# A change to a kernel

A Trainium2 kernel in raw Bass. Each change is traced through the code before it is run; then its result is given, and at the end why.

## The inputs

From the reference program:

~~~python
D_MODEL = 1024
BATCH = 1
SEQ = 256
DEPTH = 1
DEC_BATCH = 8
DEC_SEQ = 4
PAST_LEN = 2048
PAGE_SIZE = 128
LRU_WIDTH = D_MODEL
LRU_HEADS = 16
LRU_HEAD_DIM = LRU_WIDTH // LRU_HEADS
CONV_WIDTH = 4
LRU_C = 8.0
POOL_WIDTH = D_MODEL
POOL_WINDOWS = (2, 4, 8, 16)
POOL_GROUPS = len(POOL_WINDOWS)
POOL_GROUP_DIM = POOL_WIDTH // POOL_GROUPS
POOL_BUF = max(POOL_WINDOWS) - 1
N_EXPERTS = 32
TOP_K = 4
D_EXPERT = D_MODEL
SWIGLU_LIMIT = 7.0
SWIGLU_ALPHA = 1.702
PLE_DIM = 256
EPS = 1e-6
IN_COLS = LRU_WIDTH + POOL_WIDTH + 2 * D_MODEL
kernel_name = "hybrid_rglru_pool_moe_decode_step"
~~~

The reference program's inputs, by name, type and shape:

~~~text
x_prompt: float32 [1, 256, 1024]
x_sample: float32 [8, 4, 1024]
p_prompt: float32 [1, 1, 256, 256]
p_sample: float32 [1, 8, 4, 256]
state_lru_h: float32 [1, 8, 1024]
state_conv: float32 [1, 8, 3, 1024]
state_pool: float32 [1, 8, 15, 1024]
g_mix: float32 [1, 1024]
w_in: float32 [1, 1024, 4096]
conv_w: float32 [1, 4, 1024]
conv_b: float32 [1, 1024]
w_rg_a: float32 [1, 16, 64, 64]
b_rg_a: float32 [1, 1024]
w_rg_x: float32 [1, 16, 64, 64]
b_rg_x: float32 [1, 1024]
lru_lambda: float32 [1, 1024]
pool_w: float32 [1, 4, 256, 256]
pool_scale: float32 [1, 1024]
w_proj_a: float32 [1, 1024, 1024]
w_proj_b: float32 [1, 1024, 1024]
w_out: float32 [1, 1024, 1024]
g_moe: float32 [1, 1024]
w_router: float32 [1, 1024, 32]
b_router: float32 [1, 32]
w_gate_up: float32 [1, 32, 1024, 2048]
b_gate_up: float32 [1, 32, 2048]
w_down: float32 [1, 32, 1024, 1024]
b_down: float32 [1, 32, 1024]
g_ple: float32 [1, 1024]
w_ple_gate: float32 [1, 1024, 1024]
w_ple: float32 [1, 256, 1024]
g_ple_post: float32 [1, 1024]
g_final: float32 [1024]
~~~

## The kernel

This version passes the check below. Parts that the changes do not touch are left out, as marked.

~~~python
from contextlib import ExitStack
import concourse.bass as bass
from concourse import mybir
ALU = mybir.AluOpType
ACT = mybir.ActivationFunctionType
AX = mybir.AxisListType
F32 = mybir.dt.float32
BF16 = mybir.dt.bfloat16
I32 = mybir.dt.int32
U32 = mybir.dt.uint32
P = 128
D = 1024
KC = D // P
# ... lines 14 to 26 left out
NE = 32
TOPK = 4
CAP = 64
PASSES = -(-NTOK // CAP)
NCH = NE * PASSES
LIMIT, ALPHA = 7.0, 1.702
# ... lines 33 to 35 left out
SLOTS = 8
FRONT = [("in", 0, 0), ("in", 2, 1), ("in", 4, 2), ("in", 1, 3), ("in", 3, 4), ("in", 5, 5),
# ... lines 38 to 40 left out
CHUNK = {("gate", 0): (0, 3, 0), ("gate", 1): (0, 3, 1), ("hT", 1): (0, 3, 2),
         ("up", 0): (1, 3, 0), ("up", 1): (1, 3, 1), ("out", 1): (1, 3, 2),
# ... lines 43 to 60 left out
GU_PIECES, PIECES = KC // 2, KC // 2 + 2
# ... lines 62 to 65 left out
BIAS_ROWS = BIAS_PARTS * NE
V_GMIX, V_CW, V_CB, V_BRA, V_BRX, V_LAM, V_PS, V_GMOE, V_GPLE = 0, 8, 40, 48, 56, 64, 72, 80, 88
NVEC = 96
# ... lines 69 to 74 left out
    return next((k for k in range(n) if k not in AHEAD and ring_turn(k) == at), None)
def tail_place(n):
    return MOE_SLOT[(n - EXTRAS) % SLOTS]
def front_pieces():
    uses, turn = [0] * SLOTS, {}
    for w, j, s in FRONT:
        turn[(w, j)] = (s, uses[s])
        uses[s] += 1
    return turn
def z_order():
# ... lines 85 to 90 stand in the diff
def pool_behind(n):
    return n // 6 - 1 if n % 6 == 1 and 6 < n < 30 else None
def plan_psum():
    turns, uses = {}, [0] * 8
    ring, at = [0, 1, 2, 7], [0]
    def take(name, bank=None):
        if bank is None:
            bank = ring[at[0] % 4]
            at[0] += 1
        turns[name] = (bank, uses[bank])
        uses[bank] += 1
    for c in range(KC - 1):
        take(("uT", c), [0, 1, 2, 7, 3, 4, 5][c])
    take("vec0", 6)
    take(("uT", KC - 1), 6)
# ... lines 106 to 109 left out
    for n, c in enumerate(order):
# ... lines 111 to 114 left out
        if gates_behind(n) is not None:
            for i in range(4):
                take(("gate", gates_behind(n), i), 3 + i)
        if pool_behind(n) is not None:
# ... lines 119 to 136 left out
    for i, name in enumerate(late):
        bank = 4 + (i % 4 if name != ("sum", 2) else 0)
        turns[name] = (bank, uses[bank] + 2 * LATE_QUAD * (2 if bank in B_X else 1) + late_uses[bank])
        late_uses[bank] += 1
    return turns, uses, late_uses
# ... lines 142 to 146 left out
    bank, uses, first = CHUNK[kind, s]
# ... lines 148 to 152 left out
def hybrid_layer(nc, x_prompt, x_sample, p_prompt, p_sample, state_lru_h, state_conv, state_pool,
# ... lines 154 to 158 left out
    turns, bank_uses, late_uses = plan_psum()
    ctx = ExitStack()
    with ctx:
        def sb(name, shape, dt=F32):
            return ctx.enter_context(nc.sbuf_tensor(name, shape, dt))
        def sem(name):
            return ctx.enter_context(nc.semaphore(name))
        ps = ctx.enter_context(nc.psum_tensor("ps", [P, 8, 512], F32))
        ring = sb("ring", [P, SLOTS, KC, 512])
# ... lines 168 to 170 left out
        uT, ya, yb, ga, gb = (work[:, i, :].rearrange("p (c t) -> p c t", c=KC) for i in range(5))
        ident = sb("ident", [P, P])
        before = sb("before", [P, P], BF16)
# ... lines 174 to 176 left out
        spare = ring[:, 6:8, :, :].rearrange("p s a b -> p (s a b)")
# ... lines 178 to 185 left out
        vec = sb("vec", [P, NVEC])
# ... lines 187 to 193 left out
        fold = sb("fold", [P, P])
# ... lines 195 to 226 left out
        raw_vec = work[:, 4, 0:P]
# ... lines 228 to 234 left out
        up = flat_w[:, 1536:2048]
# ... lines 236 to 265 left out
        x2T = ring[:, tail_place(4), :, 0:NTOK]
        y_tok = ring[:, tail_place(5), 0:6, :].rearrange("p a b -> p (a b)").rearrange("p (t d) -> p t d", t=TT)
        sig = ring[:, tail_place(6), 0:2, :]
        square_tail = ring[:, tail_place(7), 0:2, :].rearrange("p a b -> p (a b)")
        landed = [sem(f"ring_landed{s}") for s in range(SLOTS)]
        filled = [sem(f"psum_filled{b}") for b in range(8)]
        emptied = [sem(f"psum_emptied{b}") for b in range(8)]
        x_landed = [sem(f"x_landed{t}") for t in range(TT)]
        extra_landed = [sem(f"extra_landed{x}") for x in range(EXTRAS)]
        h_kept = sem("h_kept")
# ... lines 276 to 282 stand in the diff
        consts_set = sem("consts_set")
# ... lines 284 to 290 stand in the diff
        xc_ready = sem("xc_ready")
        decay_ready = sem("decay_ready")
        decay_gated = sem("decay_gated")
        square_ready = sem("square_ready")
        mult_ready = sem("mult_ready")
        h_scanned = sem("h_scanned")
        ya_ready = sem("ya_ready")
        mixed_ready = sem("mixed_ready")
        merged_ready = sem("merged_ready")
        x_back = sem("x_back")
# ... lines 301 to 323 left out
        fold_set = sem("fold_set")
# ... lines 325 to 348 left out
        def quarter(q):
            rows = ring[:, tail_place(q // 2), :, :].rearrange("p a b -> p (a b)").rearrange("p (k c) -> p k c", k=4)
            return rows[:, 2 * (q % 2):2 * (q % 2) + 2, :]
# ... lines 352 to 354 left out
        def whole_piece(q):
            return ring[:, MOE_SLOT[q], :, :].rearrange("p a b -> p (a b)")
        def place(Q, i, q):
            at = STREAM.index((i, q))
# ... lines 359 to 362 left out
        def extra_piece(Q, i, q):
            n = Q * QUAD_PIECES + STREAM.index((i, q)) if isinstance(Q, int) else None
# ... lines 365 to 367 left out
        def wait_expert_piece(eng, Q, i, q):
            extra = extra_piece(Q, i, q)
            if extra is not None:
# ... lines 371 to 375 left out
            rows = whole_piece(s)
            return [rows[:, D * k:D * k + D] for k in range(4)]
# ... lines 378 to 381 left out
        def wait_filled(eng, name):
            bank, turn = turns[name]
            eng.wait_ge(filled[bank], turn + 1)
            return bank
        def wait_read(eng, name):
            bank, turn = turns[name]
# ... lines 388 to 394 left out
        def chunk_filled(eng, kind, m, s):
            bank, turn = chunk_turn(kind, m, s)
            eng.wait_ge(filled[bank], turn + (bank_uses[bank] + 1))
            return bank
# ... lines 399 to 403 left out
        def sums_before(bank, m, late, final=False):
# ... lines 405 to 419 left out
            def __init__(self, eng, s):
                self.eng, self.s, self.n = eng, s, 0
            def __call__(self, ins):
                ins.then_inc(self.s, 1)
                self.n += 1
                return self.n
            def need(self, n):
                self.eng.wait_ge(self.s, n)
            def link(self, ins):
                self.need(self(ins))
# ... lines 430 to 436 stand in the diff
                    else v.rearrange("a k (c p) -> (a k c) p", p=P)
                eng.dma_start(raw_vec[at:at + rows.shape[0], :], rows).then_inc(vec_landed[part], 16)
        block = ctx.enter_context(nc.Block())
        @block.sync
        def _(sp):
            def piece(dst_slot, src):
                return sp.dma_start(ring[:, dst_slot, :, :], src.rearrange("(k p) c -> p k c", p=P))
            def front_piece_used(w, j):
                bank, turn = turns[last_product(w, j)]
                sp.wait_ge(filled[bank], turn + 1)
# ... lines 447 to 457 stand in the diff
                    for kind, wg in enumerate((w_rg_a, w_rg_x)):
                        heads = wg[0].rearrange("(c q) i j -> q i c j", q=2)
                        for q in range(2):
                            at = 64 * (q ^ kind)
                            sp.dma_start(gate_a[64 * q:64 * q + 64, :, at:at + 64], heads[q]) \
                                .then_inc(gates_landed, 16)
                    sp.wait_ge(hist_landed, 16 * 3)
                    sp.dma_start(poolw[:], pool_w[0].rearrange("g (k p) c -> p g k c", p=P)).then_inc(small_landed, 16)
                    sp.dma_start(wrouter[:], w_router[0].rearrange("(k p) e -> p k e", p=P)).then_inc(small_landed, 16)
                    sp.dma_start(brouter[:], b_router[0:1, :].partition_broadcast(P)).then_inc(small_landed, 16)
                if s in holder:
                    front_piece_used(*holder[s])
                piece(s, FRONT_IN[w][:, 512 * j:512 * j + 512]).then_inc(landed[s], 16)
# ... lines 471 to 473 left out
            def piece_used(i, q, quads):
                if q == GU_PIECES - 1 or q == PIECES - 1:
                    chunk_filled(sp, "up" if q < GU_PIECES else "out", quads * 2 + i // 2, i % 2)
                else:
                    sp.wait_ge(piece_used_up[q], quads * 4 + (i + 1))
# ... lines 479 to 482 left out
            def expert_piece(r, q, e):
# ... lines 484 to 488 left out
                sp.dma_start(whole_piece(r), src).then_inc(piece_landed[r], 16)
# ... lines 490 to 494 left out
            def piece_rows(n):
# ... lines 496 to 500 left out
                rows = 4 * P * (q - GU_PIECES)
                return w_down[0, e, rows:rows + 4 * P, :].rearrange("(p k) c -> p (k c)", k=4)
            def extra_rows(n, k, dst):
                sp.dma_start(dst, piece_rows(n)[:, D * k:D * k + dst.shape[1]]).then_inc(extra_landed[AHEAD[n]], 16)
            def extra_pieces():
                sp.wait_ge(bias_cast, BIAS_PARTS)
                sp.wait_ge(merged_ready, KC)
# ... lines 508 to 510 left out
                sp.wait_ge(h_kept, 1)
                extra_rows(SLOTS + 1, 0, flat_w[:, W:W + 2 * D])
            def extra_rest():
                sp.wait_ge(squares[1], TT + 1)
                extra_rows(SLOTS, 2, flat_u[:, 2 * D:3 * D])
                sp.wait_ge(comb_ready, 1)
# ... lines 517 to 529 left out
            wait_filled(sp, ("gate", 3, 3))
            wait_filled(sp, ("pool", PG - 1, 1))
            sp.wait_ge(h_scanned, PG)
            sp.wait_ge(mult_ready, PG)
            wait_read(sp, ("z", 15))
# ... lines 535 to 545 left out
            with sp.Fori(OPENING - 1, QUADS - 2) as quads:
                quad_pieces(quads, quads * 4 + 4)
            sp.wait_ge(passes_ready, 1)
            more = sp.value_load(passes_i[0:1, 1:2], min_val=0, max_val=PASSES - 1)
            with sp.If(more > 0):
                with sp.Fori(0, more) as c:
                    with sp.Fori(0, QUADS) as q4:
                        quad_pieces(c * QUADS + q4 + (QUADS - 2), q4 * 4)
            quad_pieces(more * QUADS + (QUADS - 2), LAST)
            for q in range(4):
                ring_place_used(more * QUADS + (QUADS - 1), q // 2)
                sp.dma_start(quarter(q), w_ple_gate[0][256 * q:256 * q + 256, :]
                             .rearrange("(k p) c -> p k c", p=P)).then_inc(t_landed, 16)
            for t in range(2):
                sp.wait_ge(y_ready, t + 1)
                sp.dma_start(y_prompt[0, P * t:P * t + P, :], y_tok[:, t, :]).then_inc(y_stored, 16)
            sp.wait_ge(y_ready, TT)
            for q in range(QUARTERS):
                sp.dma_start(y_sample.rearrange("b t d -> (b t) d")[:, QW * q:QW * q + QW],
                             y_tok[own_quarter(q), 2, 0:QW]).then_inc(y_stored, 16)
            sp.wait_ge(y_stored, 16 * (2 + QUARTERS))
        @block.gpsimd
        def _(pool):
            nc.gpsimd.memset(ident[:], 0.0).then_inc(pool_step, 1)
            nc.gpsimd.memset(before[:], 1.0).then_inc(pool_step, 1)
            pool.wait_ge(pool_step, 2)
            nc.gpsimd.affine_select(out=ident[:], in_=ident[:], compare_op=ALU.not_equal, fill=1.0, base=0,
                                    pattern=[[-1, P]], channel_multiplier=1).then_inc(consts_set, 1)
            nc.gpsimd.affine_select(out=before[:], in_=before[:], compare_op=ALU.is_gt, fill=0.0, base=0,
                                    pattern=[[1, P]], channel_multiplier=-1).then_inc(consts_set, 1)
            nc.gpsimd.memset(ones[:], 1.0).then_inc(consts_set, 1)
            nc.gpsimd.iota(iota_cap[:], pattern=[[1, CAP]], base=0, channel_multiplier=0,
                           allow_small_or_imprecise_dtypes=True).then_inc(consts_set, 1)
            nc.gpsimd.iota(iota_slot[:], pattern=[[1, CAP]], base=1, channel_multiplier=0,
# ... lines 580 to 587 stand in the diff
                pool.dma_start(dst, src).then_inc(hist_landed, 16)
            pool.wait_ge(mixed_ready, 1)
            pool.dma_start(wple[:], w_ple[0].rearrange("(k p) c -> p k c", p=P)).then_inc(p_landed, 16)
            for t in range(2):
                pool.dma_start(p_tok[t], p_prompt[0, 0, P * t:P * t + P, :]).then_inc(p_landed, 16)
            pool.wait_ge(mixed_ready, PG)
            pool.dma_start(pool_sample[0, :, 0:PB - DS, :], state_pool[0, :, DS:PB, :]).then_inc(state_stored, 16)
            for t in range(2):
                pool.dma_start(x_tok[:, t, :], x_prompt[0, P * t:P * t + P, :]).then_inc(x_back, 16)
            for q in range(QUARTERS):
                pool.dma_start(x_quarters[own_quarter(q), :],
# ... lines 599 to 605 left out
            chunk_filled(pool, "out", 0, 0)
# ... lines 607 to 639 left out
        def _(pe):
            def begin(name):
                bank, turn = turns[name]
                if turn:
                    pe.wait_ge(emptied[bank], turn)
                return bank
            def turn_block(bank, col, src, rows, width=P):
                return pe.transpose(ps[0:width, bank, col:col + rows], src, ident[0:rows, 0:rows])
            def product(name, pairs, out):
                b = begin(name)
                for k, (lhs, rhs) in enumerate(pairs):
                    mm = pe.matmul(out(b), lhs, rhs, start=(k == 0), stop=(k == len(pairs) - 1))
                mm.then_inc(filled[b], 1)
            def wait_piece(w, j):
                s, turn = piece_turn[(w, j)]
                pe.wait_ge(landed[s], 16 * (turn + 1))
                return s
            def channel_block(name, s, c, rhs):
                col = (c % 4) * P
# ... lines 659 to 667 stand in the diff
                            pe.wait_ge(u_scaled, k + 1)
                        mm = pe.matmul(ps[:, b, 0:NTOK], ring[:, s, k, col:col + P], rhs[:, k, :],
                                       start=(k == 0), stop=(k == KC - 1))
                    mm.then_inc(filled[b], 1)
                    return
                product(name, [(ring[:, s, k, col:col + P], rhs[:, k, :]) for k in range(KC)],
                        lambda b: ps[:, b, 0:NTOK])
            def quarter_products(b, ks, rows, weights, merged=False):
                for k in ks:
                    if merged:
                        pe.wait_ge(merged_ready, k + 1)
                    for q in range(QUARTERS):
                        mm = pe.matmul(ps[own_quarter(q), b, 0:QW], rows[k], weights(k, q), start=(k == 0),
                                       stop=(k == len(rows) - 1))
                return mm
            def quarter_sums(g, b):
# ... lines 684 to 690 stand in the diff
            def turn_input(c, t):
                b = turns[("uT", c)][0]
                mm = turn_block(b, t * P, x_tok[0:ROWS[t], t, c * P:c * P + P], ROWS[t])
                if t == TT - 1:
                    mm.then_inc(filled[b], 1)
            for t in range(TT):
# ... lines 697 to 708 stand in the diff
            def spread_factors():
                pe.wait_ge(rstd_ready, 1)
                b = begin("rstd")
                for t in range(TT):
                    mm = pe.matmul(ps[:, b, t * P:t * P + ROWS[t]],
                                   stat[0:ROWS[t], 0, 3, t:t + 1].to_broadcast([ROWS[t], P]),
                                   ident[0:ROWS[t], 0:ROWS[t]], start=True, stop=True)
                mm.then_inc(filled[b], 1)
            def turn_histories():
                pe.wait_ge(hist_landed, 16 * 3)
                for i in range(3):
                    b = begin(("hist", i))
                    for c in range(3 * i, min(3 * i + 3, KC)):
                        turn_block(b, (c % 3) * HIST, raw_hist[:, c * P:c * P + P], P)
                        mm = turn_block(b, (c % 3) * HIST + P, raw_conv[0:24, c * P:c * P + P], 24)
                    mm.then_inc(filled[b], 1)
            seen = set()
            for n, c in enumerate(z_order()):
                s, _ = piece_turn[("in", c // 4)]
                if c // 4 not in seen and n >= RAW_BLOCKS:
                    wait_piece("in", c // 4)
                    seen.add(c // 4)
                channel_block(("z", c), s, c, rawT if n < RAW_BLOCKS else uT)
# ... lines 732 to 738 stand in the diff
                p, g = gates_behind(n), pool_behind(n)
                if p is not None:
                    if p == 0:
                        pe.wait_ge(gates_landed, 16 * GATE_LOADS)
                    pe.wait_ge(xc_ready, p + 1)
                    for i in range(2):
                        for q in range(2):
                            own = slice(64 * q, 64 * q + 64)
                            product(("gate", p, 2 * i + q), [(gate_a[own, 2 * p + i, :], xc[own, i, :])],
                                    lambda b: ps[:, b, 0:XC_W])
                if g is not None:
# ... lines 750 to 767 left out
            out_weights = [[ring[:, slots[half], k, :] for k in range(KC)] for half in range(2)]
            def turn_residual(t, h):
                wait_read(pe, ("out", h, t))
                b = begin(("xT", t, h))
                for c in range(4 if t < TT - 1 else 2):
                    mm = turn_block(b, c * P, x1[t][:, (4 * h + c) * P:(4 * h + c) * P + P], P)
                mm.then_inc(filled[b], 1)
            logits_bank = begin("logits")
            def router_logits(t):
                M = min(ROWS[t], 64)
                for k in range(KC):
                    if k % 4 == 0 and t < TT - 1 or k == 0:
                        wait_read(pe, ("xT", t, k // 4))
                    for r in range(0, ROWS[t], M):
                        channels = uT[:, k, t * P + r:t * P + r + M] if t != TILES[-1] else xT_last[:, k, r:r + M]
                        mm = pe.matmul(ps[r:r + M, logits_bank, t * NE:t * NE + NE], channels,
                                       wrouter[:, k, :], start=(k == 0), stop=(k == KC - 1))
                mm.then_inc(filled[logits_bank] if t == TILES[-1] else logits_ready, 1)
            def out_block(half, t, ks, b):
# ... lines 787 to 789 left out
                if KC - 1 in ks:
                    mm.then_inc(filled[b], 1)
            def out_half(half, t):
                out_block(half, t, range(KC), begin(("out", half, t)))
            b = begin(("out", 0, 2))
            quarter_products(b, range(KC), out_rows[2],
                             lambda k, q: out_weights[q // 2][k][:, QW * (q % 2):QW * (q % 2) + QW], merged=True) \
                .then_inc(filled[b], 1)
# ... lines 798 to 801 left out
            b = begin(("sum", 1))
            quarter_sums(1, b).then_inc(filled[b], 1)
# ... lines 804 to 809 left out
            b = begin(("out", 1, 1))
# ... lines 811 to 819 left out
            ranks = begin("rank_ahead")
            tile_ranks(ranks, 2, [])
            tile_ranks(ranks, 0, [2]).then_inc(filled[ranks], 1)
# ... lines 823 to 835 left out
            inputs_ahead = begin(("xg", "ahead"))
# ... lines 837 to 839 left out
            gather_ahead(range(1, 4)).then_inc(filled[inputs_ahead], 1)
            pe.wait_ge(member_ready, 3)
            b = begin("rank")
# ... lines 843 to 846 left out
            mm.then_inc(filled[b], 1)
            def turn_state(i, src):
                for h in range(2):
                    b = begin(("state", i, h))
                    for c in range(4):
                        mm = turn_block(b, c * P, src[:, 4 * h + c, :], P, DB + 1 if i == 2 else TAIL)
                    mm.then_inc(filled[b], 1)
            def turn_tails():
# ... lines 855 to 858 left out
                for t in range(TT):
                    b = begin(("pT", t))
                    for k in range(2):
                        mm = turn_block(b, k * P, p_tok[t][:, k * P:k * P + P], ROWS[t])
                    mm.then_inc(filled[b], 1)
            def embed():
# ... lines 865 to 867 left out
                b = begin(("spread", 2))
# ... lines 869 to 871 left out
                mm.then_inc(filled[b], 1)
                for h in range(2):
                    b = begin(("spread", h))
                    pe.matmul(ps[:, b, :], iota_slot[0:1, 0:1].to_broadcast([1, P]),
                              g_post_row[:, 512 * h:512 * h + 512], start=True, stop=True).then_inc(filled[b], 1)
                for t, h in HALVES:
                    rows = [pT[:, k, tok(t)] for k in range(2)]
                    if t < TT - 1:
                        product(("ple", t, h), [(rows[k], wple[:, k, tile_columns(t, h)]) for k in range(2)],
                                lambda b: ps[:, b, :])
                    else:
                        b = begin(("ple", t, h))
                        quarter_products(b, range(2), rows, lambda k, q: wple[:, k, QW * q:QW * q + QW]) \
                            .then_inc(filled[b], 1)
            def half(g):
                return slice(g * CAP, g * CAP + CAP)
            def gather(m, h, late):
# ... lines 889 to 895 left out
                mm.then_inc(filled[b], 1)
            def turn_hidden(m, s):
# ... lines 898 to 901 left out
                mm.then_inc(filled[b], 1)
            h_fours = up.rearrange("p (c k) -> p k c", k=4)
# ... lines 904 to 910 left out
            def gather_last_tile(c0):
                b = begin(("xg", c0))
                for c in range(c0, c0 + 2):
                    mm = gather_block(b, c, TILES[-1], True, True)
                mm.then_inc(filled[b], 1)
            def gather_rest():
                b = begin(("xg", 4))
# ... lines 918 to 920 left out
                mm.then_inc(filled[b], 1)
            def weigh_gate_up(Q, i, m, late):
                first = isinstance(m, int) and m == 0
                for k in range(KC):
# ... lines 925 to 936 left out
                    for kind, at in (("gate", 0), ("up", 1)):
# ... lines 938 to 942 left out
                        if k == KC - 1:
                            mm.then_inc(filled[b], 1)
                    if k % 2 == 1 and k < KC - 1:
                        mm.then_inc(piece_used_up[q], 1)
            def weigh_down(Q, i, j):
# ... lines 948 to 954 left out
                mm.then_inc(piece_used_up[GU_PIECES] if j == 0 else filled[b], 1)
            def add_pair(m, late, final=False):
# ... lines 957 to 959 left out
                for t, h in HALVES[-1:] + HALVES[:-1]:
# ... lines 961 to 968 left out
                    mm.then_inc(filled[bank], 1)
            def begin_gate_up(m, s):
                pe.wait_ge(pick_gu_ready, m * 2 + (s + 1))
                begin_sums("gate", m, s, pick_gu[:, s, :], 0)
                begin_sums("up", m, s, pick_gu[:, s, :], D)
# ... lines 974 to 977 left out
            def turn_pair_weights(m):
# ... lines 979 to 982 left out
                mm.then_inc(filled[B_S], 1)
            def quad(Q, late, embeds=False, last=False):
                for j in range(2):
# ... lines 986 to 994 left out
                    if embeds and j == 1:
                        pe.wait_ge(squares[2], TT)
                        b = begin(("sum", 2))
                        quarter_sums(2, b).then_inc(filled[b], 1)
# ... lines 999 to 1038 left out
            for t, h in HALVES[-1:] + HALVES[:-1]:
# ... lines 1040 to 1042 left out
                for c in range(4 if t < TT - 1 else 2):
                    mm = turn_block(b, c * P, x2[t][:, (4 * h + c) * P:(4 * h + c) * P + P], P)
# ... lines 1045 to 1058 left out
                                       start=(k == 0), stop=(k == KC - 1))
                    mm.then_inc(t_filled[b], 1)
            wait_tail_read(pe, ("x2T", 2, 0))
            b = begin_tail(("pg", 2, 0))
            quarter_products(b, range(KC), [x2T[:, k, tok(2)] for k in range(KC)],
                             lambda k, q: gate_rows(k, q // 2)[:, QW * (q % 2):QW * (q % 2) + QW]) \
                .then_inc(t_filled[b], 1)
            pe.wait_ge(squares[4], TT)
            b = begin_tail(("sum", 4))
            quarter_sums(4, b).then_inc(t_filled[b], 1)
        @block.scalar
# ... lines 1070 to 1075 stand in the diff
            def tile_squares(g, t, src, scratch):
                n = D if t < TT - 1 else QW
                nc.scalar.activation(scratch[:, 0:n], src[:, 0:n], ACT.Square, accum_out=stat[:, g, 0, t:t + 1]) \
                    .then_inc(squares[g], 1)
            act.wait_ge(stat_set, 1)
            nc.scalar.activation(root_spare[:, 0:1], stat[:, 0, 2, 0:1], ACT.Sqrt)
            for t in range(TT):
                act.wait_ge(x_landed[t], 16)
                square_sums(0, t, x_tok[0:ROWS[t], t, :], u_tok[:, t, :])
            act.wait_ge(means[0], 1)
            nc.scalar.activation(stat[:, 0, 2, :], stat[:, 0, 1, :], ACT.Sqrt).then_inc(roots[0], 1)
# ... lines 1087 to 1090 left out
            def z_block(name, buf, pad, hist, tail_buf):
# ... lines 1092 to 1094 left out
                if name[1] in z_order()[:RAW_BLOCKS]:
                    i = z_order().index(name[1])
                    act.wait_ge(z_scaled, i + 1)
                    z = z_raw[:, i, :]
                nc.scalar.copy(main, z[:, 0:SEQ])
                nc.scalar.copy(samples[:, :, pad:], z[:, SEQ:NTOK].rearrange("p (b t) -> p b t", b=DB))
                nc.scalar.copy(samples[:, :, 0:pad], hist.rearrange("p (b t) -> p b t", b=DB))
                nc.scalar.copy(tail_buf, z[:, NTOK - TAIL:NTOK]).then_inc(emptied[b], 1)
            def z_lru(p, i):
                c = 2 * p + i
                z_block(("z", c), xa[:, p % 2, i * XA_W:(i + 1) * XA_W], CONV - 1, hist_conv[:, c, :],
                        tail_a[:, c, :])
            def z_pool(p, i):
# ... lines 1108 to 1114 stand in the diff
                    for i in range(2):
                        c = 2 * p + i
                        for q in range(2):
                            b = wait_filled(act, ("gate", p, 2 * i + q))
                            own = slice(64 * q, 64 * q + 64)
                            src = own if kind == 0 else slice(64 - 64 * q, 128 - 64 * q)
                            ins = nc.scalar.activation(dst[own, i, :], ps[src, b, 0:XC_W], ACT.Sigmoid,
                                                       bias=vec[own, bias + c:bias + c + 1])
                            if kind == 0:
# ... lines 1124 to 1129 stand in the diff
                    act.wait_ge(decay_gated, 4 * p + 2 * i + 2)
                    nc.scalar.activation(a_[:, i, :], r_[:, i, :], ACT.Exp,
                                         scale=lam[:, 6, 2 * p + i:2 * p + i + 1])
                for i in range(2):
                    last = nc.scalar.activation(r_[:, i, :], r_[:, i, :], ACT.Tanh,
                                                scale=lam[:, 7, 2 * p + i:2 * p + i + 1])
                last.then_inc(decay_ready, 1)
            def lru_mult(p):
                act.wait_ge(square_ready, p + 1)
                nc.scalar.activation(r_.rearrange("p c w -> p (c w)"), xa[:, p % 2, 0:2 * XC_W], ACT.Sqrt) \
# ... lines 1140 to 1147 left out
            def pool_out(g):
                for e in range(2):
                    b = wait_filled(act, ("pool", g, e))
                    c = 2 * g + e
                    nc.scalar.activation(yb[:, c, :], ps[:, b, 0:NTOK], ACT.Identity,
                                         scale=vec[:, V_PS + c:V_PS + c + 1]).then_inc(emptied[b], 1)
            def z_gate(c):
                b = wait_filled(act, ("z", c))
                dst = ga[:, c - 16, :] if c < 24 else gb[:, c - 24, :]
                nc.scalar.activation(dst, ps[:, b, 0:NTOK], ACT.Sigmoid).then_inc(emptied[b], 1)
# ... lines 1158 to 1175 stand in the diff
            pool_out(3)
            lru_out(3)
            for c in range(26, 32):
                z_gate(c)
            act.wait_ge(bias_landed, 16 * 2 * BIAS_PARTS)
            wait_filled(act, ("b", KC - 1))
            for i in range(BIAS_PARTS):
                rows = BIAS_ROWS - NE * i
                if i:
                    act.wait_ge(bias_rest, i)
                nc.scalar.copy(bias_parts[0:rows, :], bias[0:rows, :]).then_inc(bias_cast, 1)
# ... lines 1187 to 1190 left out
            def keep_channels(t, h):
                b = wait_filled(act, ("xT", t, h))
                if t == TT - 1:
                    nc.scalar.copy(uT[:, :, tok(t)].rearrange("p (q j) s -> p q j s", j=2),
# ... lines 1195 to 1197 left out
                dst = uT[:, :, tok(t)] if t != TILES[-1] else xT_last
# ... lines 1199 to 1243 left out
            def keep_hidden(m, s):
                b = chunk_filled(act, "hT", m, s)
# ... lines 1246 to 1290 left out
            def keep_output(m, s, share=False):
                b = chunk_filled(act, "out", m, s)
                rows = o_pair[CAP * s:CAP * s + CAP, :]
                if share:
                    nc.scalar.copy(rows[:, 0:512], ps[0:CAP, b, :]).then_inc(o_half, 1)
                    return
                nc.scalar.copy(rows[:, 0:512], ps[0:CAP, b, :])
                nc.scalar.copy(rows[:, 512:1024], ps[CAP:2 * CAP, b, :]).then_inc(emptied[b], 1)
            def quad(Q, begins=False, embeds=False, ends=False):
                for j in range(2):
# ... lines 1301 to 1312 left out
                    act.wait_ge(filled[B_S], m * 2 + (bank_uses[B_S] + 1))
# ... lines 1314 to 1361 left out
        def _(dve):
            step = Chain(dve, dve_step)
            V = nc.vector
            V.memset(fold[:], 1.0).then_inc(warm_set, 1)
            V.memset(stat[:], 1.0).then_inc(stat_set, 1)
            V.memset(topf[:], -1.0)
            V.memset(wts[:], 1.0)
            for k in range(PB):
                V.memset(inv_count[:, k:k + 1], 1.0 / (k + 1))
            step.link(V.memset(xa[:].rearrange("p b (c w) -> p (b c) w", c=2)[:, :, 0:CONV - 1], 0.0))
            def mean(g, rows, cols):
# ... lines 1373 to 1379 stand in the diff
                V.tensor_scalar(rawT[:, c, :], ps[:, b, 0:NTOK], vec[:, V_GMIX + c:V_GMIX + c + 1], None, ALU.mult) \
                    .then_inc(emptied[b], 1)
                if c == 1:
                    dve.wait_ge(squares[0], TT)
                    mean(0, P, slice(0, TT))
                if c == 3:
                    dve.wait_ge(roots[0], 1)
                    V.reciprocal(stat[:, 0, 3, :], stat[:, 0, 2, :]).then_inc(rstd_ready, 1)
            dve.wait_ge(consts_set, 6)
            def scale_raw_block(n):
                b = wait_filled(dve, ("z", z_order()[n]))
                V.tensor_tensor(z_raw[:, n, :], ps[:, b, 0:NTOK], rstd_row, ALU.mult).then_inc(z_scaled, 1)
            wait_read(dve, "rstd")
            scale_raw_block(0)
            for c in range(KC):
                wait_read(dve, ("uT", c))
                V.tensor_tensor(uT[:, c, :], rawT[:, c, :], rstd_row, ALU.mult).then_inc(u_scaled, 1)
            for n in range(1, RAW_BLOCKS):
# ... lines 1398 to 1404 stand in the diff
                V.tensor_copy(expert_col[rows, 0:NE], ident[rows, rows])
                V.tensor_copy(expert_col[rows, NE:NE + 1], ident[rows, NE * i:NE * i + 1])
            for c in range(3):
                b = wait_filled(dve, ("hist", c))
                V.tensor_copy(hist[:, 3 * c:min(3 * c + 3, KC), :],
                              ps[:, b, 0:(min(3 * c + 3, KC) - 3 * c) * HIST].rearrange("p (c w) -> p c w", w=HIST)) \
                    .then_inc(emptied[b], 1)
            lm = vec[:, V_LAM:V_LAM + KC]
            L = [lam[:, k, :] for k in range(12)]
            step.link(V.tensor_scalar(L[0], lm, -1.0, None, ALU.mult))
# ... lines 1415 to 1429 left out
            def conv(p):
# ... lines 1431 to 1435 left out
                for k in range(CONV):
                    for i in range(2):
                        c = 2 * p + i
                        src = xa[:, p % 2, i * XA_W + k:i * XA_W + k + XC_W]
                        w = vec[:, V_CW + k * KC + c:V_CW + k * KC + c + 1]
                        if k == 0:
                            ins = V.tensor_scalar(xc[:, i, :], src, w, vec[:, V_CB + c:V_CB + c + 1],
# ... lines 1443 to 1501 left out
            V.tensor_tensor(wrouter[:], wrouter[:], vec[:, V_GMOE:V_GMOE + KC].unsqueeze(2).to_broadcast([P, KC, NE]),
                            ALU.mult).then_inc(router_scaled, 1)
            dve.wait_ge(mixed_ready, PG)
            step.link(V.tensor_tensor(fold[:, 0:32], ident[:, 0:32], ident[:, 32:64], ALU.add))
            step.link(V.tensor_tensor(fold[:, 0:32], fold[:, 0:32], ident[:, 64:96], ALU.add))
            step.link(V.tensor_tensor(fold[:, 0:32], fold[:, 0:32], ident[:, 96:128], ALU.add))
            for q in range(1, QUARTERS):
                last = V.tensor_copy(fold[:, own_quarter(q)], fold[:, 0:32])
# ... lines 1510 to 1517 left out
            for c in range(KC):
# ... lines 1519 to 1523 left out
                if c in (1, 3):
                    i = (c + 1) // 2
                    rows = BIAS_ROWS - NE * i
                    dve.wait_ge(bias_cast, i)
                    V.tensor_tensor(bias[0:rows, :], bias[0:rows, :], bias_parts[0:rows, :], ALU.subtract) \
                        .then_inc(bias_rest, 1)
            dve.wait_ge(x_back, 16 * (2 + QUARTERS))
            def turned(bank, t, h, at):
                if t == TT - 1:
                    return V.tensor_tensor(x2T[:, :, tok(t)].rearrange("p (q j) s -> p q j s", j=2),
                                           ps[:, bank, 0:2 * P].rearrange("p (j q s) -> p q j s", j=2, q=QUARTERS),
                                           vec[:, at:at + KC].rearrange("p (q j) -> p q j", j=2).unsqueeze(3)
                                           .to_broadcast([P, QUARTERS, 2, 32]), ALU.mult)
                return V.tensor_tensor(x2T[:, 4 * h:4 * h + 4, tok(t)], ps[:, bank, :].rearrange("p (c t) -> p c t", c=4),
                                       vec[:, at + 4 * h:at + 4 * h + 4].unsqueeze(2).to_broadcast([P, 4, P]), ALU.mult)
# ... lines 1539 to 1564 left out
            def choose(t, at):
                R = ROWS[t]
                b = turns["logits"][0]
# ... lines 1568 to 1618 left out
            slots_of("rank_ahead", slice(0, TT, 2)).then_inc(emptied[turns["rank_ahead"][0]], 1)
# ... lines 1620 to 1633 left out
            b = turns["rank"][0]
            dve.wait_ge(gain_landed, 16)
            wait_read(dve, ("xg", "ahead"))
            for c0 in (0, 2):
                inputs = wait_filled(dve, ("xg", c0))
                for c in (c0, c0 + 1):
# ... lines 1640 to 1669 left out
            def gathered(m, late):
                for h, b in enumerate(B_X):
                    dve.wait_ge(filled[b], inputs_gathered(b, m, late))
# ... lines 1673 to 1676 left out
            def add_pair(m, late, final=False):
                for t, h in HALVES[-1:] + HALVES[:-1]:
                    bank = pair_bank(t, h)
                    dve.wait_ge(filled[bank], sums_before(bank, m, late, final) + 1)
# ... lines 1681 to 1683 left out
                        .then_inc(emptied[bank], 1)
            def scale_embedding():
                for h in (2, 0, 1):
                    wait_read(dve, ("spread", h))
                dve.wait_ge(roots[2], 1)
                step.link(V.reciprocal(stat[:, 2, 3, :], stat[:, 2, 2, :]))
                for t in range(TT):
                    n, gains = (D, g_post) if t < TT - 1 else (QW, g_post_q)
                    step(V.scalar_tensor_tensor(out=ple[:, t, 0:n], in0=ple[:, t, 0:n], scalar=stat[:, 2, 3, t:t + 1],
                                                in1=gains, op0=ALU.mult, op1=ALU.mult))
# ... lines 1694 to 1703 stand in the diff
                    .then_inc(hidden_ready, 1)
            def quad(Q, e0, late, embeds=False, ends=False):
                for j in range(2):
                    m, n, e = Q * 2 + j, Q * 4 + 2 * j, e0 + 2 * j
                    first, final = isinstance(m, int) and m == 0, ends and j == 1
                    if not first:
                        chunk_filled(dve, "out", m - 1, 1)
                    pick_expert(pick_gu[:, 1, :], e + 1, scaled=True).then_inc(pick_gu_ready, 1)
                    for s in range(2):
                        pick_expert(pick_d[:, s, :], e + s, scaled=True).then_inc(pick_d_ready, 1)
# ... lines 1714 to 1755 left out
            b = chunk_filled(dve, "out", more * PAIRS + (PAIRS - 1), 1)
# ... lines 1757 to 1805 left out
~~~

## The check

Each version is built for the chip and then run in the instruction-level simulator with its race detector on. The run must end, and the outputs must be finite and agree with the reference within bounds. A version can fail by a data race, a semaphore race, a deadlock, NaN or inf, wrong values, a read of memory that it has not written, or a refusal by the build. The simulator fills memory that was never written with NaN and refuses most reads of bytes that still belong to an earlier tile. The race detector takes semaphore waits and drains, with what follows from them, as order. Queue order serves between TensorE's matmuls and transposes, except in the row-tile case below; on another engine it does not order a compute instruction's write after an earlier compute instruction's read, whatever the distance. It also counts as data races, when nothing orders them, two engines on one PSUM bank and 32-partition quadrant, reads included; two matmuls from different row tiles of one tiling mode into one bank and quadrant; and two Pool instructions in which different Q7 cores both read or both write the same 16 partitions, the cores being counted from each operand's start partition. A wait on an engine's compute instruction covers its earlier compute instructions. Most reads of SBUF or PSUM bytes last written under another tensor's name are refused, padding included.

## Change 1, to the kernel above

~~~diff
--- before.py
+++ after.py
@@ -85,6 +85,7 @@
     out = []
     for p in range(4):
         out += [2 * p, 2 * p + 1, 8 + 2 * p, 9 + 2 * p, 16 + 2 * p, 17 + 2 * p]
+    out.insert(2, out.pop(out.index(2)))
     return out + list(range(24, 32))
 def gates_behind(n):
     return n // 6 if n % 6 == 5 and n < 24 else None
@@ -276,7 +277,7 @@
         comb_ready = sem("comb_ready")
         piece_landed = [sem(f"piece_landed{i}") for i in range(SLOTS)]
         piece_used_up = [sem(f"piece_used_up{q}") for q in range(PIECES)]
-        vec_landed = [sem(f"vec_landed{i}") for i in range(2)]
+        vec_landed = [sem(f"vec_landed{i}") for i in range(3)]
         hist_landed = sem("hist_landed")
         gates_landed = sem("gates_landed")
         small_landed = sem("small_landed")
@@ -284,7 +285,7 @@
         lam_abs = sem("lam_abs")
         lam_exp = sem("lam_exp")
         rstd_ready = sem("rstd_ready")
-        first_landed = sem("first_half_landed")
+        first_landed = [sem(f"first_quarter_landed{h}") for h in range(2)]
         u_scaled = sem("u_scaled")
         warm_set = sem("warm_set")
         z_scaled = sem("z_scaled")
@@ -430,7 +431,7 @@
         FRONT_IN = {"in": w_in[0], "a": w_proj_a[0], "b": w_proj_b[0], "out": w_out[0]}
         vectors = [(V_GMIX, g_mix), (V_CW, conv_w), (V_CB, conv_b), (V_BRA, b_rg_a), (V_BRX, b_rg_x),
                    (V_LAM, lru_lambda), (V_PS, pool_scale), (V_GMOE, g_moe), (V_GPLE, g_ple)]
-        shares = [vectors[:5], vectors[5:]]
+        shares = [vectors[:1], vectors[1:5], vectors[5:]]
         def load_vectors(eng, part):
             for at, v in shares[part]:
                 rows = v.rearrange("a (c p) -> (a c) p", p=P) if v is not conv_w \
@@ -447,11 +448,12 @@
             for t in range(2):
                 sp.dma_start(x_tok[:, t, :], x_prompt[0, P * t:P * t + P, :]).then_inc(x_landed[t], 16)
             sp.dma_start(x_tok[0:32, 2, :], x_sample.rearrange("b t d -> (b t) d")).then_inc(x_landed[2], 16)
-            def half_piece(c0):
-                rows = FRONT_IN["in"][:, c0:c0 + 256].rearrange("(k p) c -> p k c", p=P)
-                return sp.dma_start(ring[:, FRONT[0][2], :, c0:c0 + 256], rows)
-            half_piece(0).then_inc(first_landed, 16)
-            half_piece(256).then_inc(landed[FRONT[0][2]], 16)
+            def first_piece(k0, k1, c0):
+                rows = FRONT_IN["in"][P * k0:P * k1, c0:c0 + 256].rearrange("(k p) c -> p k c", p=P)
+                return sp.dma_start(ring[:, FRONT[0][2], k0:k1, c0:c0 + 256], rows)
+            first_piece(0, KC // 2, 0).then_inc(first_landed[0], 16)
+            first_piece(KC // 2, KC, 0).then_inc(first_landed[1], 16)
+            first_piece(0, KC, 256).then_inc(landed[FRONT[0][2]], 16)
             holder = {FRONT[0][2]: FRONT[0][:2]}
             for w, j, s in FRONT[1:]:
                 if (w, j) == ("in", 1):
@@ -580,8 +582,8 @@
                            allow_small_or_imprecise_dtypes=True).then_inc(consts_set, 1)
             nc.gpsimd.iota(iota_pass[:], pattern=[[CAP, PASSES]], base=0, channel_multiplier=0,
                            allow_small_or_imprecise_dtypes=True).then_inc(consts_set, 1)
-            load_vectors(pool, 1)
-            pool.wait_ge(first_landed, 16)
+            load_vectors(pool, 2)
+            pool.wait_ge(first_landed[1], 16)
             for dst, src in ((raw_hist[0:DB * PB, :], state_pool[0].rearrange("b t d -> (b t) d")),
                              (raw_hist[DB * PB:P, :], state_lru_h[0]),
                              (raw_conv[0:DB * (CONV - 1), :], state_conv[0].rearrange("b t d -> (b t) d"))):
@@ -659,9 +661,9 @@
                 if name in (("z", z_order()[0]), ("z", z_order()[RAW_BLOCKS])):
                     raw = name == ("z", z_order()[0])
                     b = begin(name)
-                    if raw:
-                        pe.wait_ge(first_landed, 16)
                     for k in range(KC):
+                        if raw and k % 4 == 0:
+                            pe.wait_ge(first_landed[k // 4], 16)
                         if raw:
                             wait_read(pe, ("uT", k))
                         else:
@@ -684,7 +686,7 @@
                 return pe.matmul(ps[:, b, 0:1], fold[:], stat[:, g, 0, 2:3], start=True, stop=True)
             def warm(n):
                 for _ in range(n):
-                    pe.matmul(ps[:, turns["vec0"][0], 384:512], fold[:], fold[:], start=True, stop=True)
+                    pe.matmul(ps[:, turns[("uT", KC - 2)][0], 384:512], fold[:], fold[:], start=True, stop=True)
             pe.wait_ge(warm_set, 1)
             warm(WARM[0])
             pe.wait_ge(consts_set, 6)
@@ -697,12 +699,12 @@
                 pe.wait_ge(x_landed[t], 16)
                 for c in range(KC - 1):
                     turn_input(c, t)
+                if t == 0:
+                    pe.wait_ge(vec_landed[0], 16 * len(shares[0]))
+                    b = begin("vec0")
+                    turn_block(b, 0, raw_vec[0:V_CW, :], V_CW).then_inc(filled[b], 1)
                 if t < TT - 1:
                     warm(WARM[1 + t])
-                if t == 1:
-                    pe.wait_ge(vec_landed[0], 16 * len(shares[0]))
-                    b = begin("vec0")
-                    turn_block(b, 0, raw_vec[0:V_LAM, :], V_LAM).then_inc(filled[b], 1)
             begin(("uT", KC - 1))
             for t in range(TT):
                 turn_input(KC - 1, t)
@@ -732,7 +734,8 @@
                 if n == 0:
                     spread_factors()
                 if n == HIST_BEHIND:
-                    pe.wait_ge(vec_landed[1], 16 * len(shares[1]))
+                    for part in (1, 2):
+                        pe.wait_ge(vec_landed[part], 16 * len(shares[part]))
                     b = begin("vec1")
                     turn_block(b, 0, raw_vec[0:NVEC, :], NVEC).then_inc(filled[b], 1)
                     turn_histories()
@@ -1070,6 +1073,7 @@
         def _(act):
             step = Chain(act, act_step)
             load_vectors(act, 0)
+            load_vectors(act, 1)
             def square_sums(g, t, src, scratch):
                 nc.scalar.activation(scratch[0:ROWS[t], :], src, ACT.Square,
                                      accum_out=stat[0:ROWS[t], g, 0, t:t + 1]).then_inc(squares[g], 1)
@@ -1108,7 +1112,7 @@
                 c = 2 * p + i
                 act.wait_ge(mixed_ready, p) if p else act.wait_ge(pads_set, 1)
                 z_block(("z", 8 + c), xb[:, i, :], PB, hist_pool[:, c, :], tail_b[:, c, :])
-            def lru_gates(p):
+            def lru_gates(p, between=None):
                 if p:
                     act.wait_ge(h_scanned, p)
                 for kind, dst, bias in ((0, r_, V_BRA), (1, i_, V_BRX)):
@@ -1124,6 +1128,8 @@
                                 ins.then_inc(decay_gated, 1)
                             else:
                                 ins.then_inc(emptied[b], 1)
+                if between is not None:
+                    z_gate(between)
                 if p == 0:
                     act.wait_ge(lam_set, 1)
                 for i in range(2):
@@ -1158,18 +1164,22 @@
             for i in range(3):
                 wait_read(act, ("hist", i))
             for p in range(4):
-                z_lru(p, 0)
+                if p != 1:
+                    z_lru(p, 0)
                 if p:
                     lru_mult(p - 1)
                 z_lru(p, 1)
+                if p == 0:
+                    z_lru(1, 0)
                 if p:
                     pool_out(p - 1)
                     lru_out(p - 1)
                 z_pool(p, 0)
                 z_pool(p, 1)
                 z_gate(16 + 2 * p)
-                z_gate(17 + 2 * p)
-                lru_gates(p)
+                if p:
+                    z_gate(17 + 2 * p)
+                lru_gates(p, None if p else 17)
             z_gate(24)
             lru_mult(3)
             z_gate(25)
@@ -1373,7 +1383,7 @@
                 V.tensor_scalar(stat[0:rows, g, 1, cols], stat[0:rows, g, 0, cols], 1.0 / D, EPS,
                                 ALU.mult, ALU.add).then_inc(means[g], 1)
             b = wait_filled(dve, "vec0")
-            V.tensor_copy(vec[:, 0:V_LAM], ps[:, b, 0:V_LAM]).then_inc(emptied[b], 1)
+            V.tensor_copy(vec[:, 0:V_CW], ps[:, b, 0:V_CW]).then_inc(emptied[b], 1)
             wait_read(dve, "vec0")
             for c in range(KC):
                 b = wait_filled(dve, ("uT", c))
@@ -1398,7 +1408,7 @@
                 scale_raw_block(n)
             V.memset(xb[:, :, 0:PB], 0.0).then_inc(pads_set, 1)
             b = wait_filled(dve, "vec1")
-            V.tensor_copy(vec[:, V_LAM:NVEC], ps[:, b, V_LAM:NVEC]).then_inc(emptied[b], 1)
+            V.tensor_copy(vec[:, V_CW:NVEC], ps[:, b, V_CW:NVEC]).then_inc(emptied[b], 1)
             wait_read(dve, "vec1")
             for i in range(BIAS_PARTS):
                 rows = slice(NE * i, NE * i + NE)
@@ -1694,10 +1704,10 @@
             def swiglu(m, s):
                 b = chunk_filled(dve, "gate", m, s)
                 V.tensor_scalar(gate, ps[:, b, :], LIMIT, None, ALU.min).then_inc(emptied[b], 1)
+                b = chunk_filled(dve, "up", m, s)
+                V.tensor_scalar(up, ps[:, b, :], LIMIT, -LIMIT, ALU.min, ALU.max).then_inc(emptied[b], 1)
                 dve.wait_ge(sig_ready, m * 2 + (s + 1))
                 V.tensor_tensor(gate, gate, sg, ALU.mult).then_inc(swish_ready, 1)
-                b = chunk_filled(dve, "up", m, s)
-                V.tensor_scalar(up, ps[:, b, :], LIMIT, -LIMIT, ALU.min, ALU.max).then_inc(emptied[b], 1)
                 dve.wait_ge(swish_ready, m * 2 + (s + 1))
                 chunk_read(dve, "up", m, s)
                 V.scalar_tensor_tensor(out=up, in0=up, scalar=1.0, in1=gate, op0=ALU.add, op1=ALU.mult) \
~~~

### Trace

1. The hunks, in order.
- `z_order`: block 2 moves to position 2; ring-bank turns of z blocks.
- `vec_landed` grows to 3 semaphores; `first_landed` becomes a list of 2.
- `shares` becomes 1, 4, 4 vectors.
- SP: the first piece is loaded as k 0..3, k 4..7 (columns 0:256), then columns 256:512 on `landed[0]`.
- Pool: loads share 2, waits `first_landed[1]`.
- PE `channel_block`: waits `first_landed[k // 4]` at k = 0, 4.
- `warm`: writes the bank of `("uT", 6)` instead of `vec0`.
- `vec0` transpose moves from t == 1 to t == 0, 8 rows.
- `vec1` waits shares 1 and 2.
- ACT loads shares 0 and 1; `lru_gates` takes `between`; `z_lru(1, 0)` moves into p == 0; `z_gate(17)` moves inside `lru_gates(0)`.
- DVE: `vec` copies split at `V_CW` = 8; in `swiglu` the `up` clamp moves ahead of `sig_ready`.

2. New order. Old: 0, 1, 8, 9, 16, 17, 2, 3, 10, 11, 18, 19, 4, ... New: n0=0, n1=1, n2=2, n3=8, n4=9, n5=16, n6=17, n7=3, n8=10, n9=11, n10=18, n11=19; from n7 on both lists agree. `gates_behind(5)` = 0, so PE issues gates 0 after block 16 and before block 17. ACT for p = 0 reads 0, 1, 2, 8, 9, 16, the gate sigmoids, 17, then p = 1 reads 3, 10, 11, 18, 19. That is the PE order. Ring banks 0, 1, 2, 7 cycle: block n waits for the reader of the previous ring user, which lies earlier in ACT's order. Gates 0 on banks 3..6 wait `xc_ready >= 1`, which needs conv(0) and so z blocks 0 and 1. Block 17 is filled after gates 0 and ACT asks for it after the gate sigmoids. No cycle forms.

3. `z_lru(1, 0)` early. It writes `xa[:, 1, 0:XA_W]`, the first write to half 1 apart from the pad memset of columns `0:CONV - 1`. `lru_mult(0)` reads `xa[:, 0, ...]`, the other half. Does the scratch use of half 1 collide? `lru_mult(1)` and its square come after gates 1. The waits of conv (lines 1431 to 1435) and the pad layout in `z_block` (lines 1092 to 1094) are left out; `wait_filled` and `wait_read` go by name through `turns`.

4. Piece waits. Block 2 has col = 256, so it reads `ring[:, s, k, 256:384]`, loaded by the third DMA on `landed[0]`. The wait is `if c // 4 not in seen and n >= RAW_BLOCKS: wait_piece`. With RAW_BLOCKS = 2, n2 = block 2 waits `landed[0] >= 16` and is covered; it is also `z_order()[RAW_BLOCKS]`, so it carries the `u_scaled` waits. With RAW_BLOCKS above 2, block 2 would read unlanded columns; in the passing code block 8 would then have read piece ("in", 2) with no `wait_piece` at all, since n < RAW_BLOCKS skips it. The passing code therefore fixes RAW_BLOCKS at most 2. Block 8 now waits its piece at n3. Block 1 reads columns 128:256, covered by block 0's waits on both `first_landed` entries, each with one DMA of 16.

5. `first_landed`. k = 0 waits entry 0 (rows k 0..3), k = 4 waits entry 1 (k 4..7). Pool waits entry 1 only as pacing for history loads; it reads nothing from the ring. Each semaphore has a single increment.

6. `warm` bank. `take(("uT", c), [0, 1, 2, 7, 3, 4, 5][c])` gives c = 6 bank 5. `warm` writes `ps[:, 5, 384:512]`; the transposes write columns 0:288. DVE reads bank 5 after `filled[5]`, incremented by `turn_input(6, 2)`. Warm runs before t = 0, after t = 0 and after t = 1, none after t = 2 (`if t < TT - 1`). All warms precede the incrementing transpose, and a wait on it covers earlier PE instructions. Do the `start=True` warms spoil the uT data? The Trainium skill, "PSUM — Partial Sum Buffer", states that such a matmul clears bits, not data, and the transposes overwrite. Row tiles: the t = 2 transpose uses 32 rows after 128-row matmuls, a different tiling mode, and t = 0, 1 full-size transposes already shared that bank with it. Warm leaving bank 6 is what keeps DVE's earlier `vec0` read free of a bank conflict: after `vec0` bank 6 is next written behind `begin(("uT", 7))`, which waits `emptied[6] >= 1`.

7. `vec0`. Share 0 is `g_mix` alone, rows 0:8 of `raw_vec`; wait `vec_landed[0] >= 16`. The transpose reads `raw_vec[0:8]` while shares 1 and 2 land on rows 8 and up: disjoint partitions. DVE copies `vec[:, 0:8]` and uses `V_GMIX + c` after `wait_read(dve, "vec0")`.

8. `vec1`. Waits 64 on each of `vec_landed[1]`, `[2]`: four DMAs each, the full count. Rows: conv_w 8:40, conv_b 40:48, 48:56, 56:64, share 2 64:96; all 96 rows written. Who reads columns 8:64 of `vec`, now written later? conv on DVE, after `wait_read(dve, "vec1")`. ACT's gate bias `vec[own, bias + c]` with V_BRA, V_BRX: ACT waits `filled` of gate 0, whose matmul waited `xc_ready >= 1` from conv(0), issued after DVE's wait on the `vec1` copy. The chain orders it. ACT also waits the `hist` reads, later DVE instructions. `raw_vec` aliases `gb`; its first write `z_gate(24)` comes long after.

9. `z_gate(17)` between gates and Exp. It writes `ga[:, 1, :]` and reads its ring bank. The Exp waits `decay_gated >= 2i + 2` unchanged. For kind 0 reads of a gate bank there is no `emptied`; kind 1 increments it, unchanged. `ga` is `work[:, 3]`; any earlier alias there was already overwritten by `z_gate(16)` and 17 at an earlier point in the passing code, and 17 now runs later. `z_gate` is defined after `lru_gates` but before the call.

10. `swiglu`. The `up` clamp writes `up` after `chunk_filled(dve, "up", m, s)` only, no longer after `sig_ready`. Who read `up` earlier? The previous chunk's `scalar_tensor_tensor` and PE's `turn_hidden` through `h_fours`. The write-after-read on `up` needs PE's fill of this up chunk to follow `turn_hidden` of the previous chunk, or `sig_ready` to have supplied that order. `sig_ready` follows ACT's sigmoid, which follows the gate clamp and gate fill. Gate and up are filled in the same `k == KC - 1` trip of `weigh_gate_up`, up after gate, so the up fill covers every PE instruction the gate fill covers. What remains is ACT's own order: ACT may run `keep_hidden` of the previous chunk, waiting PE's hT fill, before the sigmoid. If `turn_hidden(m, 0)` is issued after `weigh_gate_up` of s = 1, that ACT wait would have been the closing link. But the gate clamp already overwrites `gate`, read by the previous `scalar_tensor_tensor`: at s = 1 after the gate fill alone, so there the gate fill follows `hidden_ready` of the previous chunk, which PE waits for `turn_hidden`; at s = 0 of a later pair DVE has also waited `chunk_filled(dve, "out", m - 1, 1)`. The quad order (lines 986 to 1038) is left out; the printed lines point to `turn_hidden` preceding the fill. Deadlock: up fill does not need `swish_ready` of its own chunk. `chunk_read(dve, "up")` still orders the clamp before its reader.

11. Weighing. No printed line shows a certain fault. The riskiest new access is the early `up` clamp, closed by `chunk_filled(dve, "up", m, s)` given that PE's previous `turn_hidden` precedes that fill; next is block 2 reading columns 256:384, closed by `wait_piece` at n = 2. The version is expected to pass, with a data race the likeliest alternative.

Verdict before the run: it passes the check (chance of passing: 77 in 100).

### Result

The version passed the check. It also gave the right result on a Trainium2 chip.

## Why change 1 passed

A near version failed with a data race:

~~~text
PsumBankConflict: PSUM bank conflict (core 0): DVE READ(ps) and the earlier PE WRITE(ps) both use PSUM bank 6, partitions 0-31, and nothing orders them: the earlier instruction is PE instruction #26 and engine DVE is only synchronized with PE instructions through #16.
Prior Instruction I-926 :  PE Matmult out=[dt.float32@ps_set+3456:[[4096, 128], [1, 128]]] in=[dt.float32@fold_set:[[128, 128], [1, 128]], dt.float32@fold_set:[[128, 128], [1, 128]]] start_tensor_calc=True stop_tensor_calc=True tile_size=(128, 128) tile_position=(0, 0) 
[cut]
~~~

From that version to this one:

~~~diff
--- before.py
+++ after.py
@@ -687,5 +687,5 @@
             def warm(n):
                 for _ in range(n):
-                    pe.matmul(ps[:, turns["vec0"][0], 384:512], fold[:], fold[:], start=True, stop=True)
+                    pe.matmul(ps[:, turns[("uT", KC - 2)][0], 384:512], fold[:], fold[:], start=True, stop=True)
             pe.wait_ge(warm_set, 1)
             warm(WARM[0])
~~~

The change moves the `vec0` transpose from `t == 1` to `t == 0`, ahead of `warm(WARM[1 + t])`. `take("vec0", 6)` puts it in bank 6. DVE reads `ps[:, b, 0:V_CW]` after `wait_filled(dve, "vec0")` alone, which covers PE up to that transpose and no further. In the first kernel the transpose came after the last warm, so the same wait covered every warm.

The near version kept `warm` on `turns["vec0"][0]`. The message shows a PE Matmult of `fold` with `fold`, I-926, in bank 6. Its offset 3456 is 6 × 512 + 384, the warm's columns. It is PE instruction #26, while DVE is synchronized only through #16. The DVE read is likely the `vec` copy; the message does not name it.

The deciding rule is in the message. The Trainium skill, "PSUM — Partial Sum Buffer", agrees: two engines on one bank and quadrant collide even at disjoint columns.

The line that holds is `turns[("uT", KC - 2)][0]`, bank 5. DVE first reads bank 5 after `filled[5]`, incremented by `turn_input(6, 2)`, and `if t < TT - 1` leaves no warm after it. Bank 6 is next written behind `begin(("uT", KC - 1))`, which waits `emptied[6] >= 1`. The chip run gave the right result.

The trace in hindsight. Step 6 decided it: banks 5 and 6, the last warm before `turn_input(6, 2)`, and the move off bank 6 as what frees the `vec0` read. Step 11 ranked the `up` clamp and block 2 as riskiest; the near version broke at the warm bank. Step 4 inferred `RAW_BLOCKS` at most 2 from the passing code, its value being left out. Step 3 rested on the left-out conv waits, and step 10 guessed the quad order, most of whose lines are left out. The pass settles for the check that block 2's read, the early `z_lru(1, 0)` and the early `up` clamp are ordered; it does not show which lines order them.

To carry over. When a PE write that hands a PSUM bank to another engine moves earlier in PE's order, list every later PE write to that bank, filler matmuls such as `warm` included. Each in a 32-partition quadrant that the reader touches must precede the increment the reader waits on, or wait for the reader; disjoint columns do not help.
